# A change to a kernel

A Trainium2 kernel in raw Bass. Each change is traced through the code before it is run; then its result is given, and at the end why.

## The inputs

From the reference program:

~~~python
D_MODEL = 2048
BATCH = 1
SEQ = 256
DEPTH = 2
DEC_BATCH = 8
DEC_SEQ = 8
PAST_LEN = 2048
PAGE_SIZE = 128
MIX_WIDTH = D_MODEL
SB_HEAD_DIM = 64
SB_WIDTH = MIX_WIDTH // 4
SB_HEADS = SB_WIDTH // SB_HEAD_DIM
SB_BLOCK = 128
SB_BIAS_NEAR = -4.0
SB_BIAS_FAR = -10.0
SSD_HEAD_DIM = 64
SSD_WIDTH = MIX_WIDTH // 2
SSD_HEADS = SSD_WIDTH // SSD_HEAD_DIM
SSD_GROUPS = 2
SSD_STATE = 128
SSD_CONV = 4
SSD_CHUNK = 128
SSD_CONV_DIM = SSD_WIDTH + 2 * SSD_GROUPS * SSD_STATE
POOL_WIDTH = MIX_WIDTH - SB_WIDTH - SSD_WIDTH
POOL_WINDOWS = (2, 4, 8, 16)
POOL_GROUPS = len(POOL_WINDOWS)
POOL_GROUP_DIM = POOL_WIDTH // POOL_GROUPS
POOL_HIST = max(POOL_WINDOWS) - 1
D_FF = ((8 * D_MODEL // 3 + 255) // 256) * 256
FFN_CONV = 3
RMS_EPS = 1e-6
SPLITS = (SB_WIDTH, 2 * SB_WIDTH, 3 * SB_WIDTH,
          3 * SB_WIDTH + SSD_WIDTH,
          3 * SB_WIDTH + SSD_WIDTH + SSD_CONV_DIM,
          3 * SB_WIDTH + SSD_WIDTH + SSD_CONV_DIM + SSD_HEADS)
~~~

The reference program's inputs, by name, type and shape:

~~~text
x_prompt: float32 [1, 256, 2048]
x_sample: float32 [8, 8, 2048]
cache_k: float32 [2, 160, 128, 8, 64]
cache_v: float32 [2, 160, 128, 8, 64]
page_table: int32 [8, 16]
state_ssm: float32 [2, 8, 16, 64, 128]
state_ssm_conv: float32 [2, 8, 3, 1536]
state_pool: float32 [2, 8, 15, 512]
state_ffn_conv: float32 [2, 8, 2, 5632]
norm1: float32 [2, 2048]
w_in: float32 [2, 2048, 4624]
sb_bias: float32 [2, 8]
ssd_conv_w: float32 [2, 4, 1536]
ssd_conv_b: float32 [2, 1536]
dt_bias: float32 [2, 16]
a_log: float32 [2, 16]
d_skip: float32 [2, 16]
ssd_norm: float32 [2, 1024]
pool_w: float32 [2, 4, 128, 128]
pool_scale: float32 [2, 512]
w_out: float32 [2, 2048, 2048]
norm2: float32 [2, 2048]
w_gate: float32 [2, 2048, 5632]
w_up: float32 [2, 2048, 5632]
ffn_conv_w: float32 [2, 3, 5632]
ffn_conv_b: float32 [2, 5632]
w_down: float32 [2, 5632, 2048]
final_norm: float32 [2048]
~~~

## The kernel

This version passes the check below. Parts that the changes do not touch are left out, as marked.

~~~python
import concourse.bass as bass
from concourse import mybir
from collections import namedtuple
from contextlib import ExitStack
F32 = mybir.dt.float32
F32R = mybir.dt.float32r
I32 = mybir.dt.int32
ALU = mybir.AluOpType
ACT = mybir.ActivationFunctionType
AX = mybir.AxisListType
ds = bass.ds
P = 128
D = 2048
DEPTH = 2
SEQ = 256
NB = 8
NT = 8
PAST = 2048
PAGE = 128
PAGES = PAST // PAGE
SAMP = NB * NT
TOK = SEQ + SAMP
KT = D // P
SBW = 512
SBH = 8
SBT = SBW // P
DH = 64
SSW = 1024
SSH = 16
SST = SSW // P
NG = 2
NS = 128
CVD = SSW + 2 * NG * NS
CVT = CVD // P
CVK = 4
POOLW = 512
PLT = POOLW // P
WINS = (2, 4, 8, 16)
PH = 15
FF = 5632
FT = FF // P
FK = 3
EPS = 1e-6
DTC = 3 * SBW + SSW + CVD
XPC = DTC + SSH
ZC = 3 * SBW
XBC = ZC + SSW
NEG = -1.0e30
PARTS = (16, 16, 12)
B_QKV, B_XBC, B_Z, B_XP, B_OUT = 0, 3, 6, 8, 9
B_PART = []
_b = 13
for _t in PARTS:
    B_PART.append((_b, _b + _t // 2))
    _b += _t // 2 + 4
BODIES = _b
PAIRS = NB // 2
CHUNKS = 4 * PAIRS
CPAGES = 4
RING = 8
GROUPS = 2 * CHUNKS
M_IN, M_MIX = 1, 2
MEETS = 2
TAILS = 64 + 2 * 64 + 32
MIX = {0: ("b", 0), 1: ("x", 0, 0), 2: ("x", 0, 1), 3: ("cum", 0), 4: ("dec",), 5: ("ctail", 0),
       6: ("c", 0, 0), 7: ("c", 0, 1), 8: ("c", 0, 2), 9: ("c", 0, 3), 10: ("ctail", 1), 11: ("y", 0, 0),
       12: ("ctail", 2), 13: ("y", 0, 1), 14: ("ptail", 0), 15: ("y", 0, 2), 16: ("ptail", 1), 17: ("y", 0, 3),
       19: ("s", 0), 20: ("s", 1), 21: ("s", 2), 22: ("s", 3),
       23: ("b", 1), 24: ("x", 1, 0), 25: ("x", 1, 1), 26: ("cum", 1), 27: ("pool", 0), 28: ("pool", 1), 29: ("pool", 2),
       30: ("c", 1, 0), 31: ("c", 1, 1), 32: ("c", 1, 2), 33: ("c", 1, 3), 34: ("n", 0),
       35: ("y", 1, 0), 36: ("n", 1), 37: ("y", 1, 1), 38: ("y", 1, 2), 39: ("pool", 3), 40: ("y", 1, 3),
       41: ("b", 2), 42: ("x", 2, 0), 43: ("x", 2, 1), 44: ("cum", 2),
       46: ("c", 2, 0), 47: ("c", 2, 1), 48: ("c", 2, 2), 49: ("c", 2, 3),
# ... lines 74 to 83 stand in the diff
USE = {step: (i % 2, i // 2) for i, (slot, step) in enumerate(sorted(MIX.items()))}
USES = tuple(sum(b == bank for b, _ in USE.values()) for bank in range(2))
C_N1, C_N2, C_CW, C_CB, C_SN, C_PS = 0, 16, 32, 80, 92, 100
C_FW, C_FB, NPAR = 104, 236, 280
K_ID, K_GE, K_LE, K_ONE, K_NEG, K_SLE, K_SONE, K_SNEG, K_CNT, K_SEQ, K_HEAD, K_TOK, NCON = (
    0, 128, 256, 384, 512, 896, 960, 1024, 1088, 1152, 1160, 1162, 1194)
Views = namedtuple("Views", "hh hl qkv q k v z v_tok hbuf za prow plrow crow k_tok rn an kT wz lq zn rz wq o_rows y y_lo"
                            " y_hi xw s_seq snew seg cs csS cbm bm sel p1 p2 pdiff fh fl")
def build(nc, a, o):
    with ExitStack() as ctx:
        at = [16512]
        def sb_at(name, shape, dt, offset):
            return nc.alloc_sbuf_tensor_at(name, shape, dt, offset=offset)
        def size(shape):
            n = 4
            for s in shape[1:]:
                n *= s
            return n
        def sb(name, shape, dt=F32):
            off = at[0]
            at[0] += (size(shape) + 31) // 32 * 32
            return sb_at(name, shape, dt, off)
        def sem(name):
            return ctx.enter_context(nc.semaphore(name))
        x = sb("x", [P, KT, TOK])
        hh_at = at[0]
        hh = sb("hh", [P, KT, TOK], F32R)
        hl_at = at[0]
        hl = sb("hl", [P, KT, TOK], F32R)
        ah_at = at[0]
        ah = sb("ah", [P, KT, TOK], F32R)
        al_at = at[0]
        al = sb("al", [P, KT, TOK], F32R)
        raw_at = at[0]
        raw = sb("raw", [P, 4, 8, 256])
        w_at = at[0]
        wh = sb("wh", [P, 2, 8, 256], F32R)
        wl = sb("wl", [P, 2, 8, 256], F32R)
        con = sb("con", [P, NCON])
        tok_m = sb("tok_m", [P, SBT, 2, NT])
        neg_m = sb("neg_m", [P, PAIRS * SAMP])
        head_m = sb("head_m", [P, 2])
        hot_m = sb("hot_m", [P, SBH])
        eights = sb("eights", [P, 2, 16])
        places = sb("places", [P, 4, NT])
        par = sb("par", [P, NPAR])
        hbias = sb("hbias", [P, SBH])
        hot = sb("hot", [P, SBH])
        hb = sb("hb", [P, 1])
        dskip = sb("dskip", [P, SST])
        skips = sb("skips", [P, SSH])
        dtb = sb("dtb", [SSH, 2])
        cend = sb("cend", [SSH, 10])
        ext_at = at[0]
        ext = sb("ext", [P, 2, SEQ + CVK - 1 + NB * (NT + CVK - 1)])
        rstd = sb("rstd", [P, TOK])
        hist_at = at[0]
        hist_c = sb("hist_c", [P, CVT, 24])
        tail_c = sb("tail_c", [P, CVT, 27])
        wdt_at = at[0]
        wdt_raw = sb("wdt_raw", [P, KT, SSH])
        wdt_hi = sb("wdt_hi", [P, KT, SSH], F32R)
        wdt_lo = sb("wdt_lo", [P, KT, SSH], F32R)
        dtT = sb("dtT", [SSH, 2, TOK])
        pages = sb("pages", [1, NB * PAGES], I32)
        xc_at = at[0]
        xc = sb("xc", [P, CVT, TOK])
        xp_at = at[0]
        XPL = SEQ + PH + NB * (NT + PH)
        xp = sb("xp", [P, PLT, XPL])
        assert at[0] <= nc.sbuf_usable_end, at[0]
        wnT = sb_at("wnT", [SAMP, PAIRS, P], F32, wdt_at)
        sn = sb_at("sn", [P, PAIRS * SAMP], F32, wdt_at + 2048)
        sp = sb_at("sp", [P, 2, 384], F32, wdt_at)
        kT1 = sb_at("kT1", [P, SBT, 512], F32, w_at + 16384)
        kring = sb_at("kring", [P, RING, SBW], F32, raw_at)
        sq2 = [sb_at("sq0", [P, 512], F32, raw_at + 16384), sb_at("sq1", [P, 512], F32, raw_at + 18432)]
        qp = sb_at("qp", [P, PAIRS, 2, SBT, 32], F32, raw_at + 20480)
        vring = sb_at("vring", [P, RING, SBW], F32, w_at)
        xtok = sb_at("xtok", [P, SSW + NG * NS], F32, raw_at + 24576)
# ... lines 164 to 329 left out
        def _(sync):
# ... lines 331 to 346 left out
            for l in range(DEPTH):
# ... lines 348 to 373 left out
                for q in range(CHUNKS):
                    for k in range(RING):
# ... lines 376 to 390 left out
                        for i in range(4, NB):
                            if slot == SLOT["N", i - 4, 1] + 3:
# ... lines 393 to 425 left out
        def _(pool):
# ... lines 427 to 451 left out
            for l in range(DEPTH):
# ... lines 453 to 527 left out
                def state_rows(i):
                    if i >= 2:
                        written(pool, l, "N", i - 2, 1)
# ... lines 531 to 534 left out
                def state_out(i):
                    read(pool, l, "N", i, 0)
                    read(pool, l, "N", i, 1)
# ... lines 538 to 543 left out
                for qn in range(CHUNKS + 3):
                    for k in range(8):
# ... lines 546 to 565 left out
                        for i in range(NB):
                            if slot == SLOT["N", i, 1] + 1:
# ... lines 568 to 606 left out
        def _(act):
# ... lines 608 to 685 left out
            for l in range(DEPTH):
# ... lines 687 to 764 left out
                def step(s):
                    if s not in MIX:
                        return
                    kind, *at = MIX[s]
                    b, bank = USE[MIX[s]][0], ps[MIX_BANKS[USE[MIX[s]][0]]]
                    if kind == "s":
                        h = at[0]
                        written(act, l, *MIX[s])
# ... lines 773 to 776 left out
                    elif kind == "pool":
                        written(act, l, *MIX[s])
                        act.activation(hh[:, SBT + SST + at[0], :], bank[:, 0:TOK], ACT.Copy,
                                       scale=par[:, C_PS + at[0]:C_PS + at[0] + 1]).then_inc(p_hi, 1)
                    elif kind == "T":
                        i, h = at
                        written(act, l, *MIX[s])
                        if i >= 2 and h == 0:
                            written(act, l, "Y", i - 2)
# ... lines 786 to 802 left out
                def norm_y(s):
                    if s == SLOT["sum", 1] + 1:
                        act.wait_ge(y_ms, l + 1)
                        act.activation(rstd[:], rstd[:], ACT.Sqrt).then_inc(y_root, 1)
                    t = s - (SLOT["sum", 1] + 4)
# ... lines 808 to 810 left out
                for qn in range(CHUNKS + 3):
                    for k in range(8):
# ... lines 813 to 821 left out
                        if MIX.get(8 * qn + k - 1, ("",))[0] == "c":
                            exponentials(*MIX[8 * qn + k - 1][1:])
# ... lines 824 to 880 left out
        def _(pe):
# ... lines 882 to 964 left out
            for l in range(DEPTH):
# ... lines 966 to 1131 left out
                def step(s):
                    if s not in MIX:
                        return
                    kind, *at = MIX[s]
                    b, n = USE[MIX[s]]
# ... lines 1137 to 1222 left out
                    elif kind == "Y":
# ... lines 1224 to 1230 left out
                    elif kind == "N":
# ... lines 1232 to 1239 left out
                    elif kind == "sum":
# ... lines 1241 to 1303 left out
        def _(dve):
# ... lines 1305 to 1474 left out
            for l in range(DEPTH):
# ... lines 1476 to 1652 left out
                def step(s):
                    if s not in MIX:
                        return
                    kind, *at = MIX[s]
                    b, bank = USE[MIX[s]][0], ps[MIX_BANKS[USE[MIX[s]][0]]]
                    if kind in ("s", "T"):
                        return
                    written(dve, l, *MIX[s])
# ... lines 1661 to 1673 left out
                    elif kind == "b":
                        dve.tensor_copy(xtok[0:T, SSW:], bank[0:T, 0:256])
                        dve.tensor_copy(tk[0:T, 0:2, :], bank[0:T, 256:288].rearrange("p (i h) -> p i h", i=2)
                                        ).then_inc(mix_read[b], 1)
                        dve.drain()
                    elif kind == "x":
                        j = at[1]
                        dve.tensor_tensor(xtok[0:T, 512 * j:512 * j + 512].rearrange("p (h d) -> p h d", h=8),
                                          bank[0:T, :].rearrange("p (h d) -> p h d", h=8),
                                          tk[0:T, 0, 8 * j:8 * j + 8].unsqueeze(2).broadcast_to([T, 8, DH]), ALU.mult
                                          ).then_inc(mix_read[b], 1)
                    elif kind == "cum":
                        dve.tensor_scalar(tk[0:T, 2, :], bank[0:T, 0:16], -1.0, None, ALU.mult)
                        dve.tensor_copy(tk[0:T, 4, :], bank[0:T, 0:16])
                        dve.drain()
                        dve.tensor_tensor(tk[0:T, 3, :], bank[0:T, 16:32], tk[0:T, 2, :], ALU.add)
                        le = tri_le if blk < 2 else con[0:T, K_SLE:K_SLE + T]
                        dve.tensor_tensor(cbm[0:T, :, 0:T], bank[0:T, P:P + 2 * T].rearrange("p (g t) -> p g t", g=2),
                                          le.unsqueeze(1).broadcast_to([T, NG, T]), ALU.mult).then_inc(mix_read[b], 1)
                    elif kind == "y":
                        j = at[1]
                        for i in range(2):
                            mm = dve.scalar_tensor_tensor(y[:, 2 * j + i, cols], xc[:, 2 * j + i, cols],
                                                          dskip[:, 2 * j + i:2 * j + i + 1],
                                                          bank[:, i * T:(i + 1) * T], ALU.mult, ALU.add)
                        mm.then_inc(mix_read[b], 1)
                    elif kind == "n":
                        h = at[0]
                        for j in range(4 * h, 4 * h + 4):
                            mm = dve.scalar_tensor_tensor(snew[:, j, :], snat[:, j, :], dec[:, j, 1:2],
                                                          bank[:, (j % 4) * NS:(j % 4 + 1) * NS], ALU.mult, ALU.add)
                        mm.then_inc(mix_read[b], 1)
                    elif kind == "ctail":
                        dve.tensor_copy(ctail[:, 512 * at[0]:512 * at[0] + 512], bank[0:27, :]).then_inc(mix_read[b], 1)
                    elif kind == "ptail":
                        rows = (PH, NB * PH)[at[0]]
                        dve.tensor_copy((ptailP, ptail)[at[0]][0:rows, :], bank[0:rows, :]).then_inc(mix_read[b], 1)
                    elif kind == "dec":
                        dve.tensor_copy(dec[:], bank[:, 0:80].rearrange("p (j c) -> p j c", j=SST)
                                        ).then_inc(mix_read[b], 1)
                    elif kind == "pool":
                        g = at[0]
                        dve.wait_ge(p_hi, l * PLT + g + 1)
                        dve.scalar_tensor_tensor(pool_lo[:, g, :], bank[:, 0:TOK], par[:, C_PS + g:C_PS + g + 1],
                                                 hh[:, SBT + SST + g, :].bitcast(F32), ALU.mult, ALU.subtract
                                                 ).then_inc(mix_read[b], 1)
                    elif kind == "Y":
                        i = at[0]
                        v5 = bank[:, 0:128].rearrange("p (j e t) -> p j e t", j=SST, e=2)
                        for e in range(2):
                            r = slice(DH * e, DH * e + DH)
                            dst = y[r, :, SEQ + i * NT:SEQ + (i + 1) * NT]
                            mm = dve.tensor_tensor(dst, dst, v5[r, :, e, :], ALU.add)
                        mm.then_inc(mix_read[b], 1)
                    elif kind == "N":
                        i, h = at
                        dst = s_seq[i % 4][:, 4 * h:4 * h + 4, :]
                        if h == 0:
                            dve.wait_ge(s_decayed, l * NB + i + 1)
                        dve.tensor_tensor(dst, dst, bank[:].rearrange("p (j n) -> p j n", j=4), ALU.add
                                          ).then_inc(mix_read[b], 1)
                    elif kind == "sum":
                        cols = slice(0, SEQ) if at[0] == 0 else slice(SEQ, TOK)
                        mm = dve.tensor_scalar(rstd[:, cols], bank[:, cols], 1.0 / SSW, EPS, ALU.mult, ALU.add)
                        mm.then_inc(mix_read[b], 1)
                        if at[0] == 1:
                            dve.drain().then_inc(y_ms, 1)
                def head_weights(blk, j):
                    T, n = tokens(blk)[1], 4 * blk + j
                    dve.wait_ge(c_exp, l * 12 + n + 1)
                    mm = dve.scalar_tensor_tensor(seg[n % 4][0:T, :, 0:T], seg[n % 4][0:T, :, 0:T], 1.0,
                                                  cbm[0:T, j // 2, 0:T].unsqueeze(1).broadcast_to([T, 4, T]),
                                                  ALU.min, ALU.mult)
                    if blk:
                        read(dve, l, "c", blk, j)
                        t0 = tokens(blk)[0]
                        dst = cs[j][:] if blk == 1 else csS[:, 4 * j:4 * j + 4, :]
                        mm = dve.tensor_tensor(dst, dst, xc[:, SST + NG + j // 2, t0:t0 + T].unsqueeze(1).broadcast_to(
                            [P, 4, T]), ALU.mult)
                    mm.then_inc(c_w, 1)
                def norm_y(s):
                    cols = slice(SEQ, TOK)
                    if s == SLOT["Y", NB - 1] + 1:
                        dve.tensor_tensor(y[:, :, cols], y[:, :, cols], z[:, :, cols], ALU.mult)
                        dve.drain()
                        dve.tensor_tensor(z[:, :, cols], y[:, :, cols], y[:, :, cols], ALU.mult)
                        dve.drain()
                        dve.tensor_tensor(z[:, 0:4, cols], z[:, 0:4, cols], z[:, 4:8, cols], ALU.add).then_inc(y_sq_s, 1)
                    if s == SLOT["sum", 1] + 2:
                        dve.wait_ge(y_root, l + 1)
                        dve.reciprocal(rstd[:], rstd[:])
                        dve.drain()
                    t = s - (SLOT["sum", 1] + 3)
                    if 0 <= t < SST:
                        dve.scalar_tensor_tensor(y[:, t, :], y[:, t, :], par[:, C_SN + t:C_SN + t + 1], rstd[:],
                                                 ALU.mult, ALU.mult).then_inc(y_normed, 1)
                    t = s - (SLOT["sum", 1] + 5)
                    if 0 <= t < SST:
                        dve.wait_ge(y_high, l * SST + t + 1)
                        dve.tensor_tensor(y_lo[:, t, :], y[:, t, :], y_hi[:, t, :].bitcast(F32), ALU.subtract)
                dve.wait_ge(kv_stored, l * 64 + 64)
                for qn in range(CHUNKS + 3):
                    for k in range(8):
                        slot = 8 * qn + k
                        if qn < CHUNKS and k % 2:
                            key_copy(qn, k)
                        if k == 3 and 1 <= qn <= CHUNKS:
                            chunk_relu(qn - 1)
                        if k == 5 and 1 <= qn <= CHUNKS:
                            chunk_argument(qn - 1)
                        if k == 6 and qn >= 6 and qn % 4 == 2:
                            pair_low((qn - 6) // 4)
                        if k == 7 and qn >= 5 and qn % 4 == 1:
                            pair_mask((qn - 5) // 4)
                        if slot - 3 in MIX and MIX[slot - 3][0] == "c":
                            head_weights(*MIX[slot - 3][1:])
                        step(slot)
                        norm_y(slot)
                dve.memset(ext[:], 0.0)
                meet(dve, "dve", stage(l, M_MIX))
                def ffn_low(i, g):
                    for t in (4 * i + 2 * g, 4 * i + 2 * g + 1):
                        plane_low(l * 2 + 2, ffn_plane(fh, t), ffn_plane(fl, t), t, C_N2)
                def gate_history():
                    dve.wait_ge(frow_T, l + 1)
                    for part in range(4):
                        dve.tensor_copy(hist_f[:, 11 * part:11 * part + 11, :].rearrange("p c k -> p (c k)"),
                                        ps[4 + part][:, 0:11 * 16])
                    dve.drain()
                sum_bodies(l, B_OUT, None, 8, ffn_low, scale=gate_history)
                lo(l, B_PART[0][0], 0)
                take(l, B_OUT, 3, 1, take_sum)
                lo(l, B_PART[0][0], 1)
                ffn_low(3, 0)
                ffn_low(3, 1)
                left, t0, done = None, 0, 0
                for part, tiles in enumerate(PARTS):
                    up, down = B_PART[part]
                    def take_gate_up(i, g, banks, t0=t0, done=done):
                        if g == 0:
                            c0 = i * 2 + t0
                            e2 = ext_fill(banks, lambda t: hist_f[:, ds(c0 + t, 1), :].rearrange(
                                "p c (b k) -> p (c b) k", b=NB), 2)
                            for t in range(2):
                                dve.tensor_copy(tail_f[:, ds(c0 + t, 1), 0:2].rearrange("p c k -> p (c k)"),
                                                ext[:, t, E0 - 2:E0])
                                dve.tensor_copy(tail_f[:, ds(c0 + t, 1), 2:].rearrange("p c (b k) -> p (c b) k", b=NB),
                                                e2[:, t, :, H3 + NT - 2:])
                            conv(lambda t: gc[:, t, :], e2, FK, lambda kk, t: par[:, ds(c0 + (t + C_FW + kk * FT), 1)],
                                 lambda t: par[:, ds(c0 + (t + C_FB), 1)]).then_inc(conv_done, 1)
                        else:
                            dve.wait_ge(silu_done, l * 22 + i + (done + 1))
                            for t in range(2):
                                dve.tensor_tensor(gc[:, t, :], gc[:, t, :], rstd[:], ALU.mult)
                            dve.drain()
                            for t in range(2):
                                mm = dve.tensor_tensor(gc[:, t, :], gc[:, t, :], banks[t][:, 0:TOK], ALU.mult)
                            mm.then_inc(group_out, 1)
                            dve.drain()
                            dve.tensor_copy(hh[:, ds(i * 2, 2), :], gc[:])
                            dve.drain()
                            dve.tensor_tensor(hl[:, ds(i * 2, 2), :], gc[:], hh[:, ds(i * 2, 2), :].bitcast(F32),
                                              ALU.subtract)
                            dve.drain()
                    left = bodies(l, up, tiles // 2, left, take_gate_up,
                                  scale=None if part else (lambda: norm_scale(l * 2 + 2)),
# ... lines 1840 to 1942 left out
~~~

## The check

Each version is built for the chip and then run in the instruction-level simulator with its race detector on. The run must end, and the outputs must be finite and agree with the reference within bounds. A version can fail by a data race, a semaphore race, a deadlock, NaN or inf, wrong values, a read of memory that it has not written, or a refusal by the build. The simulator fills memory that was never written with NaN and refuses most reads of bytes that still belong to an earlier tile.

## Change 1, to the kernel above

~~~diff
--- before.py
+++ after.py
@@ -74,10 +74,10 @@
        51: ("y", 2, 0), 52: ("sum", 0), 53: ("y", 2, 1), 54: ("y", 2, 2), 55: ("T", 0, 0), 56: ("y", 2, 3),
        57: ("T", 0, 1), 59: ("Y", 0), 60: ("N", 0, 0), 61: ("N", 0, 1), 65: ("T", 1, 0), 66: ("T", 1, 1)}
 for _i in range(2, NB):
-    _s = 67 + 5 * (_i - 2)
-    MIX.update({_s: ("T", _i, 0), _s + 1: ("Y", _i - 1), _s + 2: ("T", _i, 1), _s + 3: ("N", _i - 1, 0),
-                _s + 4: ("N", _i - 1, 1)})
-MIX.update({98: ("Y", 7), 99: ("N", 7, 0), 100: ("N", 7, 1), 101: ("sum", 1)})
+    _s = 67 + 7 * (_i - 2)
+    MIX.update({_s: ("T", _i, 0), _s + 2: ("Y", _i - 1), _s + 3: ("T", _i, 1), _s + 5: ("N", _i - 1, 0),
+                _s + 6: ("N", _i - 1, 1)})
+MIX.update({110: ("Y", 7), 112: ("N", 7, 0), 113: ("N", 7, 1), 114: ("sum", 1)})
 SLOT = {step: slot for slot, step in MIX.items()}
 assert len(SLOT) == len(MIX)
 MIX_BANKS = (3, 7)
~~~

### Trace

1. The diff has one hunk with two parts.
   - Samples 2 to 7: base `_s` goes from 67+5(i-2) to 67+7(i-2), and offsets from 0,1,2,3,4 to 0,2,3,5,6.
   - Tail: Y7, N7, N7, sum1 go from 98, 99, 100, 101 to 110, 112, 113, 114.
   - Touched: `MIX`, `SLOT` and `USE`, hence PSUM banks 3 and 7, `mix_read`, `s_seq`, `y`, `z`, `rstd`, `y_hi` and `y_lo`. No shape, address or operand changes.

2. Do slots collide? For i=2: 67, 69, 70, 72, 73. For i=4: 81, 83, 84, 86, 87. For i=7: 102, 104, 105, 107, 108. Then 110, 112, 113, 114. All are distinct and above 66, so `assert len(SLOT) == len(MIX)` holds.

3. Do banks or counts move? `USE` enumerates `sorted(MIX.items())`. The old order was T i0, Y i-1, T i1, N i-1 0, N i-1 1, then Y7, N70, N71, sum1. The new order is identical. Every step keeps its bank parity and use number, so the `written` and `read` arguments and `USES` are unchanged.

4. Does a loop end before its last step? CHUNKS is 16, so compute loops over CHUNKS+3 cover slots 0 to 151. DVE's `norm_y` work ends at sum1+5+7 = 126. ACT's printed offset, sum1+4+t, ends at 125. Pool's last `SLOT["N", 7, 1] + 1` is 114. Sync's state points are N01+3=64, N11+3=76, N21+3=83, N31+3=90. All are reached.

5. Does a reloaded state arrive before its transpose in slot order? Sample 4: load point 64, T at 81. Sample 5: 76, T at 88. Sample 6: 83, T at 95. Sample 7: 90, T at 102. The old last pair was 84 and 92, so the gaps grew. Pool's `state_out` points are 62, 74, 81, 88, each two slots before its sync point.

6. Can sync block a ring load that PE needs before N completes? Old sync points were 64, 74, 79, 84, k = 0, 2, 7, 4. New ones are k = 0, 4, 3, 2. With N at k=1 and sync at k=4 (73, 76), the phase equals the old 81, 84. With N at k=7 and sync at k=2 (87, 90), it equals the old 71, 74. Only N at 80 with sync at 83 is a new phase. It asks for the chunk's work one slot earlier and has ring work one slot less advanced. The load lines 376 to 390 are left out, but they stand before the state test in the slot. No printed line makes a cycle.

7. ACT at T(i,0) waits on `written(act, l, "Y", i - 2)`. For i=2, slot 67 against Y0 at 59; i=3, 74 against Y1 at 69; i=7, 102 against Y5 at 97. The producers are earlier. T(i,1) to Y(i) is 70 to 76, against 69 to 73 before. No backward wait appears.

8. DVE at N(i,0) waits `s_decayed >= l*NB+i+1`. The decay's placement is left out; the printed Pool wait is `written(pool, l, "N", i - 2, 1)` for i>=2. For i=7 that is N51 at 101, before N70 at 112. The wait still points backwards.

9. One local DVE order changes. Formerly slot 99 ran `step` for N70, then `norm_y` gated `y` and squared into `z`. Now the gating is at 111 and N70 at 112. Does either touch the other's bytes? N70 adds a bank into `s_seq[3]`; the gating handles sample columns of `y` and `z` after Y7 at 110, with drains between dependent operations. `y_sq_s` still rises before sum1. The operands are different views, whose addresses are left out.

10. Norm chain: DVE sum at 114 drains into `y_ms`; ACT takes the root at 115; DVE waits `y_root` at 116, takes the reciprocal and drains; normalised tiles fall at 117 to 124; ACT rounds at 118 to 125; DVE waits `y_high` at 119 to 126. Each wait names an earlier slot. Everything issues before `meet(dve, "dve", stage(l, M_MIX))`.

11. Could delayed state work overlap reused memory? The mapping of `s_seq`, `y_lo` and `xw`, and any weight prefetch after sync's last slot, are left out. Printed handoffs use counters, not slot distance. The Trainium skill states that engines synchronise only through semaphores, so extra spacing alone removes no ordering.

12. The riskiest new access is the state reload at sync slot 83 beside the key and value ring. It closes as far as printed by the N21 and `state_out` points at 80 and 81. The unchanged use order and backward-pointing waits favour a pass; hidden alias timing or a fixed Pool slot is the remaining risk.

Verdict before the run: it passes the check (chance of passing: 82 in 100).

### Result

The version failed with a data race.

~~~text
RaceCondition: Single-core race (core 0)
READ(y_0_132) without proper synchronization with prior op WRITE(y_0_132) which is DVE instruction #612, but this READ is only synchronized with DVE instructions through #610.
Prior Instruction I-28578 : DVE TensorTensor wait:S[mix_mm0]>=46 out=[dt.float32@y_0_132_set+312:[[2560, 64], [320, 8], [1, 8]]] in=[dt.float32@y_0_132_set+312:[[2560, 64], [320, 8], [1, 8]], dt.float32@ps3_set:[[512, 64], [16, 8], [1, 8]]] op=AluOpType.add 
Current Instruction I-28585 : DVE TensorTensor out=[dt.float32@y_0_132_set+256:[[2560, 128], [320, 8], [1, 64]]] in=[dt.float32@y_0_132_set+256:[[2560, 128], [320, 8], [1, 64]], dt.float32@z_0_114_set+256:[[2560, 128], [320, 8], [1, 64]]] op=AluOpType.mult 
~~~

## Trying a fix

The message names `y`: DVE #612 is a `tensor_tensor` add at offset 312, that is `SEQ + 7 * NT`, over 64 partitions, so half `e = 0` of Y7. The reader is the multiplication at offset 256 over all 64 sample columns, the first line of `norm_y`'s gating. It is synchronised only through #610. `SLOT["Y", NB - 1] + 1` puts it at slot 111. The tail line moved Y7 to 110 and N70 to 112, so slot 111 has no `step`, and `chunk_relu` no longer falls there: old slot 99 had k = 3, slot 111 has k = 7. Likely N70's waits or left-out code in `chunk_relu` ordered the pair before. Step 9 credits the drains, but all stand after this multiplication. A repair must complete both Y7 writes before it; a drain at the reader does so wherever N70 stands.

~~~diff
--- before.py
+++ after.py
@@ -1755,4 +1755,5 @@
                     cols = slice(SEQ, TOK)
                     if s == SLOT["Y", NB - 1] + 1:
+                        dve.drain()
                         dve.tensor_tensor(y[:, :, cols], y[:, :, cols], z[:, :, cols], ALU.mult)
                         dve.drain()
~~~

The drain orders the gating after both halves of Y7, in both layers, while the spread slots stay. It raises no semaphore and takes no memory, so no count or space total moves. The later printed reads of `y`, `z` and `rstd` already follow a drain or a counter. What remains is a second fault behind the first: a left-out alias or a ring wait at the new phases. The unchanged order of the steps makes that less likely. Chance of passing: 82 in 100.

The patched version passed the check.

The pass confirms that a drain between Y7's adds and the gating closes the reported race and that no further fault shows; the patched version was not run on a chip. The patch cures the fault and keeps all the new slots. What ordered the pair before stays a guess at left-out lines.

## Why change 1 failed

The rule is on the Trainium skill's VectorE page: program order does not make a same-engine read-after-write safe; a semaphore, or one intervening VectorE op in what was measured, removes the stale read.

Before the change, `key_copy(12, 3)`, `chunk_relu(11)` and N70 stood between the adds and the gating. By `USE`, N70 lies on the other bank from Y7, so a bank handoff of its own would not cover Y7's adds; a drain or wait inside `chunk_relu` is the likelier accidental protection. The helper bodies are left out, so this is unsettled.

At slot 111 `key_copy(13, 7)` and `pair_mask(2)` stand ahead of the gating. Whether they issue an op that would hide the hazard is not printed, so harm on a chip is unclear (not run).

The trace in hindsight. Step 9 went wrong. It found the exact place, "Formerly slot 99 ran `step` for N70, then `norm_y`", but asked only whether N70 and the gating share bytes. It never asked what ordered Y7's write of `y` before the gating's read. Its phrase "with drains between dependent operations" fails for the first pair: the `"Y"` branch ends with `mm.then_inc(mix_read[b], 1)` and no drain. The patched version adds the missing one.

Printed lines showed the risk: slot 110 writes `y`, 111 is absent from `MIX`, and `norm_y(111)` reads `y` with no drain or wait of its own, while the later dependent pairs in that block are drained.

Step 11's "extra spacing alone removes no ordering" is also wrong. The new slots changed which instructions stand between the write and the read, and the ordering was lost with that change. Its "Printed handoffs use counters, not slot distance" fails for this pair: the gating is placed by `SLOT["Y", NB - 1] + 1` and waits on no counter. Step 12 then looked for the risk in the state reload, in aliases and in a fixed Pool slot, while the race lies between two instructions of VectorE on `y`. The slot arithmetic of steps 2, 5, 7, 8 and 10 recounts correctly.

To carry over. When a schedule change moves a step out from between a VectorE write and a dependent VectorE read, check that a drain or a chain of waits still orders them, since what stood between may have held the only one.
